# A change to a kernel

A Trainium2 kernel in Tile for eight cores. Each change is traced through the code before it is run; then its result is given, and at the end why.

## The inputs

From the reference program:

~~~python
D_MODEL = 1024
BATCH = 1
SEQ = 2048
DEPTH = 1
CHUNK = 64
N_MIXERS = 2
CONV_WIDTH = 3
N_HEADS = 16
HEAD_DIM = D_MODEL // N_HEADS
LEFT_CHUNKS = 8
BAND = (LEFT_CHUNKS + 1) * CHUNK
MAX_REL_DIST = 256
N_REL = 2 * MAX_REL_DIST + 1
D_FF = (((8 * D_MODEL + 2) // 3 + 255) // 256) * 256
N_CONV_LAYERS = (DEPTH + N_MIXERS - 1) // N_MIXERS
N_ATTN_LAYERS = DEPTH // N_MIXERS
N_ADA = 6
RMS_EPS = 1e-6
NEG_INF = -1e30
kernel_name = "hybrid_conv_chunkattn_sandwich_adaln"
_drawn_inputs = setup_float32
def setup_float32(seed: int = 0) -> dict:
    key = jax.random.key(0)
    ks = jax.random.split(key, 14)
    f32 = jnp.float32
    sd = D_MODEL ** -0.5
    x = jax.random.normal(ks[0], (BATCH, SEQ, D_MODEL), f32)
    c = jax.random.normal(ks[1], (BATCH, D_MODEL), f32)
    ada_w = jax.random.normal(ks[2], (DEPTH, D_MODEL, N_ADA * D_MODEL), f32) * (0.5 * sd)
    ada_b = jax.random.normal(ks[3], (DEPTH, N_ADA * D_MODEL), f32) * 0.02
    norm_gains = 1.0 + 0.02 * jax.random.normal(ks[4], (DEPTH, 4, D_MODEL), f32)
    conv_w_in = jax.random.normal(ks[5], (N_CONV_LAYERS, D_MODEL, 3 * D_MODEL), f32) * sd
    conv_w = jax.random.normal(ks[6], (N_CONV_LAYERS, CONV_WIDTH, D_MODEL), f32) * (CONV_WIDTH ** -0.5)
    conv_w_out = jax.random.normal(ks[7], (N_CONV_LAYERS, D_MODEL, D_MODEL), f32) * sd
    attn_w_qkv = jax.random.normal(ks[8], (N_ATTN_LAYERS, D_MODEL, 3 * D_MODEL), f32) * sd
    attn_rel_bias = jax.random.normal(ks[9], (N_ATTN_LAYERS, N_HEADS, N_REL), f32) * 0.1
    attn_w_out = jax.random.normal(ks[10], (N_ATTN_LAYERS, D_MODEL, D_MODEL), f32) * sd
    ffn_w_gate_up = jax.random.normal(ks[11], (DEPTH, D_MODEL, 2 * D_FF), f32) * sd
    ffn_w_down = jax.random.normal(ks[12], (DEPTH, D_FF, D_MODEL), f32) * (D_FF ** -0.5)
    return {"x": x, "c": c, "ada_w": ada_w, "ada_b": ada_b, "norm_gains": norm_gains,
            "conv_w_in": conv_w_in, "conv_w": conv_w, "conv_w_out": conv_w_out,
            "attn_w_qkv": attn_w_qkv, "attn_rel_bias": attn_rel_bias, "attn_w_out": attn_w_out,
            "ffn_w_gate_up": ffn_w_gate_up, "ffn_w_down": ffn_w_down}
def setup_float32(seed=0):
    import zlib
    import numpy as np
    out = dict(_drawn_inputs(seed))
    spreads = {}
    factors = {'norm_gains': 3.769}
    for name, (base, spread) in spreads.items():
        noise = np.random.default_rng([zlib.crc32(name.encode()), seed]).standard_normal(out[name].shape)
        drawn = base * np.exp(spread * noise) if base else spread * noise
        out[name] = __import__('jax').numpy.asarray(drawn.astype(out[name].dtype))
    for name, factor in factors.items():
        out[name] = (out[name] * factor).astype(out[name].dtype)
    return out
def setup_inputs():
    return {k: jnp.asarray(v).astype(jnp.bfloat16) for k, v in setup_float32(0).items()}
~~~

## The kernel

This version passes the check below.

~~~python
import numpy as np
import ml_dtypes
import concourse.bass as bass
from concourse import mybir
from concourse.kernels.custom_comms.operand import get_peer_info
from concourse.libnrt import PhysicalAddress, logical_to_physical_core_id
ACT = mybir.ActivationFunctionType
ALU = mybir.AluOpType
AX = mybir.AxisListType
BF = mybir.dt.bfloat16
F32 = mybir.dt.float32
EPS = 1e-6
D = 1024
KC = 8
T = 256
FF = 2816
FB = 22
JS = 6
FS = 8
def input_shard_spec():
    return {
        "c": (None, ("core_a", "core_b", "hbm")),
        "ada_w": (None, ("core_a", "core_b", "hbm"), None),
    }
def kernel(tc, ins, outs):
    nc = tc.nc
    x = ins["x"]
    c = ins["c"]
    ada_w = ins["ada_w"]
    ada_b = ins["ada_b"]
    gains = ins["norm_gains"]
    w_in = ins["conv_w_in"]
    w_cv = ins["conv_w"]
    w_o = ins["conv_w_out"]
    w_gu = ins["ffn_w_gate_up"]
    w_dn = ins["ffn_w_down"]
    out = outs[0]
    groups = [list(range(8))]
    mask_dram = nc.inline_tensor(
        np.repeat((np.arange(8) > 0).astype(np.float32), 128).reshape(1024, 1), name="halo_mask")
    ident_dram = nc.inline_tensor(np.eye(128).astype(ml_dtypes.bfloat16), name="ident_bf")
    xr = x[0]
    with (
        tc.tile_pool(name="const", bufs=1) as cp,
        tc.tile_pool(name="w", bufs=24) as wp,
        tc.tile_pool(name="act", bufs=1) as act,
        tc.tile_pool(name="tmp", bufs=4) as tmp,
        tc.tile_pool(name="yp", bufs=2) as yp,
        tc.tile_pool(name="ps", bufs=8, space=bass.MemoryType.PSUM) as ps,
        tc.manual_schedule(engines={mybir.EngineType.PE}),
    ):
        def bank():
            return ps.tile([128, 512], F32, name="bank")
        def after(later, earlier):
            tc.add_manual_dep(
                later.ins, earlier.ins.name,
                mybir.DependencyInfo(mybir.DependencyClass.Sync, mybir.DependencyReason.DATA), reason="load pacing")
        nhalf = cp.tile([128, 1], F32, name="nhalf")
        nc.vector.memset(nhalf[:], -0.5)
        primed = cp.tile([128, 1], F32, name="primed")
        xs = [act.tile([128, D], BF, name=f"x{t}") for t in range(2)]
        xh = act.tile([2, D], BF, name="xh")
        xh2 = act.tile([128, 16], BF, name="xh2")
        ident = cp.tile([128, 128], BF, name="ident")
        hm = cp.tile([128, 1], F32, name="hm")
        rows = cp.tile([13, D], BF, name="rows")
        c_t = cp.tile([128, 1], BF, name="c_t")
        nc.sync.dma_start(c_t[:], c[0, :].rearrange("(p o) -> p o", o=1))
        ada0 = wp.tile([128, 2048], BF, name="wt")
        nc.sync.dma_start(ada0[:], ada_w[0, :, 0:2048])
        with tc.manual_schedule(engines={mybir.EngineType.Activation}):
            nc.scalar.activation(primed[:], nhalf[:], ACT.Silu)
            pid = nc.scalar.partition_id()
            halo_at = (pid * T + 2046) % 2048
            early = nc.scalar.dma_start(xh2[:], xr[bass.ds(halo_at, 2), :].rearrange("t (p f) -> (t p) f", f=16))
            for t in range(2):
                nc.scalar.dma_start(xs[t][:], xr[bass.ds(pid * T + t * 128, 128), :])
            nc.scalar.dma_start(xh[:], xr[bass.ds(halo_at, 2), :])
        with tc.manual_schedule(engines={mybir.EngineType.Pool}):
            nc.gpsimd.dma_start(ident[:], ident_dram[:])
            nc.gpsimd.dma_start(rows[0:6, :], ada_b[0].rearrange("(a d) -> a d", a=6))
            nc.gpsimd.dma_start(rows[6:10, :], gains[0])
            nc.gpsimd.dma_start(rows[10:13, :], w_cv[0])
        chain = []
        DEPTH_Q = 3
        def stream(dst, src):
            one = nc.sync.dma_start(dst, src)
            if len(chain) >= DEPTH_Q:
                after(one, chain[-DEPTH_Q])
            chain.append(one)
            return one
        def load_cols(w, lo):
            wt = wp.tile([128, KC, 256], BF, name="wt")
            stream(wt[:], w[0, :, lo:lo + 256].rearrange("(k p) n -> p k n", p=128))
            return wt
        def load_rows(w, q):
            wt = wp.tile([128, 2, D], BF, name="wt")
            stream(wt[:], w[0, q * 256:(q + 1) * 256, :].rearrange("(k p) n -> p k n", p=128))
            return wt
        def load_ada(lo, n):
            at = wp.tile([128, 2048], BF, name="wt")
            stream(at[:, 0:n * D], ada_w[0, :, lo * D:(lo + n) * D])
            return at
        zeros = cp.tile([128, 512], BF, name="zeros")
        junk = act.tile([128, D], BF, name="junk")
        hT = act.tile([128, KC, T + 2], BF, name="hT")
        zT = act.tile([128, KC, T], BF, name="zT")
        def powr(ss, n):
            rs = tmp.tile([128, 1], F32, name="rs")
            nc.gpsimd.tensor_tensor(rs[:n], ss[:n, 0:1], nhalf[:n], ALU.pow)
            return rs
        def add_eps(ss, n, nsum):
            if nsum == 2:
                nc.vector.tensor_scalar(ss[:n, 0:1], ss[:n, 0:1], ss[:n, 1:2], EPS, ALU.add, ALU.add)
            else:
                nc.vector.tensor_scalar(ss[:n, 0:1], ss[:n, 0:1], EPS, None, ALU.add)
        def rstd(ss, n, nsum):
            add_eps(ss, n, nsum)
            return powr(ss, n)
        def diag(rs, n, name):
            dg = act.tile([128, 128], BF, name=name)
            nc.vector.tensor_scalar(dg[:n, :n], ident[:n, :n], rs[:n], None, ALU.mult)
            return dg
        c_act = cp.tile([128, 1], BF, name="c_act")
        def warm(n):
            pw = bank()
            for _ in range(n):
                nc.tensor.matmul(pw[:], zeros[:, 0:128], zeros[:], start=True, stop=True)
        def exchange(tiles, n, name):
            part = cp.tile([128, n], F32, name=f"part{name}")
            allp = cp.tile([128, 8, n], F32, name=f"allp{name}")
            pp = bank()
            for m in range(n):
                nc.tensor.matmul(pp[:, m:m + 1], tiles[m // 16][:, (m % 16) * 128:(m % 16 + 1) * 128], c_act[:],
                                 start=True, stop=True)
            ev = nc.vector.tensor_copy(part[:], pp[:, 0:n])
            with tc.collective(replica_groups=groups, shared_outs=[allp[:]], sems=1) as cc:
                inc = cc.remote_dma_broadcast_einops(allp[:], part[:], remote_sem=cc.sems[0], repeat="R p f -> S p R f")
                cc.wait_inc(cc.sems[0], inc, acquire=[allp[:]])
            return allp, n, ev
        def total(allp, n, name):
            mod = cp.tile([128, n], F32, name=f"mod{name}")
            nc.vector.tensor_reduce(mod[:], allp[:].rearrange("p r k -> p k r"), AX.X, ALU.add)
            return mod
        def mods(mod, chunk, row, gain, name):
            sh = cp.tile([128, 2, KC], F32, name=f"sh{name}")
            sc = cp.tile([128, KC], F32, name=f"sc{name}")
            nc.vector.tensor_tensor(sh[:], mod[:, chunk * 8:chunk * 8 + 16].rearrange("p (a k) -> p a k", a=2),
                                    cols[:, row:row + 2, :], ALU.add)
            nc.vector.scalar_tensor_tensor(sc[:], sh[:, 1, :], 1.0, cols[:, gain, :], ALU.add, ALU.mult)
            return sh, sc
        with tc.manual_schedule(engines={mybir.EngineType.DVE, mybir.EngineType.Activation}):
            nc.vector.memset(zeros[:], 0.0)
            selh = cp.tile([128, 2], BF, name="selh")
            nc.vector.memset(selh[:], 0.0)
            for t in range(2):
                nc.vector.memset(selh[t * 64:(t + 1) * 64, t:t + 1], 1.0)
            nc.scalar.activation(c_act[:], c_t[:], ACT.Silu)
            nc.scalar.dma_start(hm[:], mask_dram[bass.ds(pid * 128, 128), :])
            warm(9)
            parts = act.tile([128, 4], F32, name="ssparts")
            ssx = act.tile([128, 3], F32, name="ssx")
            rsx = act.tile([128, 3], F32, name="rsx")
            hsq = act.tile([128, 1], F32, name="hsq")
            hsb = act.tile([128, 1], BF, name="hsb")
            nc.vector.memset(ssx[:], 1.0)
            zflat = zT[:].rearrange("p k t -> p (k t)")
            junks = [junk[:, 0:512], junk[:, 512:1024], zflat[:, 0:512], zflat[:, 512:1024]]
            ex0 = exchange([ada0], 16, "0")
            w00 = wp.tile([128, KC, 256], BF, name="wt")
            for q in range(2):
                one = stream(w00[:, q * 4:q * 4 + 4, :],
                             w_in[0, q * 512:(q + 1) * 512, D:D + 256].rearrange("(k p) n -> p k n", p=128))
                after(one, ex0[2] if q else early)
            win = [[w00] + [load_cols(w_in, s * D) for s in (2, 0)]]
            nc.vector.scalar_tensor_tensor(zflat[:, 1024:1040], xh2[:], 1.0 / 1024.0, xh2[:], ALU.mult, ALU.mult,
                                           accum_out=hsq[:])
            nc.vector.tensor_copy(hsb[:], hsq[:])
            hp = bank()
            nc.tensor.matmul(hp[0:2, 0:1], selh[:], hsb[:], start=True, stop=True)
            warm(3)
            def sq_half(t):
                nc.scalar.activation(junks[t], xs[t][:, 0:512], ACT.Square, scale=1.0 / 32.0,
                                     accum_out=parts[:, 2 * t:2 * t + 1])
                nc.vector.scalar_tensor_tensor(junks[2 + t], xs[t][:, 512:], 1.0 / 1024.0, xs[t][:, 512:],
                                               ALU.mult, ALU.mult, accum_out=parts[:, 2 * t + 1:2 * t + 2])
            sq_half(0)
            nc.vector.tensor_scalar(ssx[0:2, 1:2], hp[0:2, 0:1], EPS, None, ALU.add)
            nc.vector.tensor_scalar(ssx[:, 0:1], parts[:, 0:1], parts[:, 1:2], EPS, ALU.add, ALU.add)
            nc.gpsimd.tensor_tensor(rsx[:, 0:2], ssx[:, 0:2], nhalf[:].to_broadcast([128, 2]), ALU.pow)
            sq_half(1)
            nc.vector.tensor_scalar(ssx[:, 2:3], parts[:, 2:3], parts[:, 3:4], EPS, ALU.add, ALU.add)
            nc.gpsimd.tensor_tensor(rsx[:, 2:3], ssx[:, 2:3], nhalf[:], ALU.pow)
            colp = ps.tile([128, KC, 16], BF, name="bank")
            for k in range(KC):
                nc.tensor.transpose(colp[:, k, 0:13], rows[:, k * 128:(k + 1) * 128], ident[0:13, 0:13])
            cols = cp.tile([128, 13, KC], F32, name="cols")
            nc.vector.tensor_copy(cols[:], colp[:, :, 0:13].rearrange("p k r -> p r k"))
            warm(3)
            dg_a = diag(rsx[:, 0:1], 128, "dga")
            dg_h = diag(rsx[0:2, 1:2], 2, "dgh")
            mod0 = total(ex0[0], ex0[1], "0")
            dg_b = diag(rsx[:, 2:3], 128, "dgb")
            sh, sc = mods(mod0, 0, 0, 6, "a")
            xts = [bank() for _ in range(KC)]
            for k in range(KC):
                nc.tensor.matmul(xts[k][:, 2:130], xs[0][:, k * 128:(k + 1) * 128], dg_a[:], start=True, stop=True)
            for k in range(KC):
                nc.tensor.matmul(xts[k][:, 0:2], xh[:, k * 128:(k + 1) * 128], dg_h[0:2, 0:2], start=True, stop=True)
            for k in range(KC):
                nc.tensor.matmul(xts[k][:, 130:258], xs[1][:, k * 128:(k + 1) * 128], dg_b[:], start=True, stop=True)
            for k in range(KC):
                if k % 2:
                    nc.scalar.activation(hT[:, k, :], xts[k][:, 0:T + 2], ACT.Identity, bias=sh[:, 0, k:k + 1],
                                         scale=sc[:, k:k + 1])
                else:
                    nc.vector.tensor_scalar(hT[:, k, :], xts[k][:, 0:T + 2], sc[:, k:k + 1], sh[:, 0, k:k + 1],
                                            ALU.mult, ALU.add)
            pc01 = [bank(), bank()]
            for k in range(KC):
                for j in range(2):
                    nc.tensor.matmul(pc01[j][:, 0:T + 2], w00[:, k, j * 128:(j + 1) * 128], hT[:, k, :],
                                     start=(k == 0), stop=(k == KC - 1))
        us = {}
        zdone = {}
        def conv_mm(j, which, p, lo, hi):
            wl = win[j // 2][which]
            cs = (j % 2) * 128
            a = lo if lo or which == 2 else -2
            for k in range(KC):
                nc.tensor.matmul(p[:, 0:hi - a], wl[:, k, cs:cs + 128], hT[:, k, a + 2:hi + 2],
                                 start=(k == 0), stop=(k == KC - 1))
        def conv_block(j, lo, hi, hook=None):
            banks = [bank(), bank(), bank()]
            for which, p in enumerate(banks):
                if which == 2 and hook is not None:
                    hook()
                conv_mm(j, which, p, lo, hi)
            conv_post(j, lo, hi, *banks)
        def conv_post(j, lo, hi, pc, pv, pb):
            l0 = lo if lo else -2
            n, m = hi - l0, hi - lo
            if lo == 0:
                u = tmp.tile([128, T + 2], BF, name="u")
                us[j] = u
            u = us[j]
            c_sb = tmp.tile([128, T + 2], BF, name="c_sb")
            if lo == 0:
                nc.scalar.copy(c_sb[:, 2:n], pc[:, 2:n])
                nc.scalar.activation(c_sb[:, 0:2], pc[:, 0:2], ACT.Copy, scale=hm[:])
            else:
                nc.scalar.copy(c_sb[:, 0:n], pc[:, 0:n])
            nc.vector.tensor_tensor(u[:, l0 + 2:hi + 2], pv[:, 0:n], c_sb[:, 0:n], ALU.mult)
            t0 = tmp.tile([128, T], F32, name="t0")
            nc.scalar.activation(t0[:, 0:m], u[:, lo + 2:hi + 2], ACT.Copy, scale=cols[:, 12, j:j + 1])
            nc.vector.scalar_tensor_tensor(t0[:, 0:m], u[:, lo + 1:hi + 1], cols[:, 11, j:j + 1], t0[:, 0:m], ALU.mult, ALU.add)
            nc.vector.scalar_tensor_tensor(t0[:, 0:m], u[:, lo:hi], cols[:, 10, j:j + 1], t0[:, 0:m], ALU.mult, ALU.add)
            zdone[j] = nc.vector.tensor_tensor(zT[:, j, lo:hi], pb[:, 0:m], t0[:, 0:m], ALU.mult)
        win.append([load_cols(w_in, s * D + 256) for s in (1, 2, 0)])
        ada12 = [load_ada(2, 2), load_ada(4, 1)]
        win.append([load_cols(w_in, s * D + 512) for s in (1, 2, 0)])
        win.append([load_cols(w_in, s * D + 768) for s in (1, 2, 0)])
        wo = [load_rows(w_o, q) for q in range(4)]
        pv01, pb01 = [bank(), bank()], [bank(), bank()]
        for which, pair in ((1, pv01), (2, pb01)):
            for j in range(2):
                conv_mm(j, which, pair[j], 0, T)
                if which == 2:
                    conv_post(j, 0, T, pc01[j], pv01[j], pb01[j])
        conv_block(2, 0, T)
        box = []
        conv_block(3, 0, T, lambda: box.append(exchange(ada12, 24, "1")))
        ex1 = box[0]
        conv_block(4, 0, T)
        conv_block(5, 0, 128)
        g_ = nc.gpsimd
        def folded(allp):
            for w in (4, 2, 1):
                g_.tensor_tensor(allp[:, 0:w, :], allp[:, 0:w, :], allp[:, w:2 * w, :], ALU.add)
        allp1 = ex1[0]
        folded(allp1)
        mod1 = cp.tile([128, 3, KC], F32, name="mod1")
        g_.tensor_tensor(mod1[:, 0:2, :], allp1[:, 0, 0:16].rearrange("p (a k) -> p a k", a=2), cols[:, 2:4, :], ALU.add)
        g_.tensor_tensor(mod1[:, 2, :], allp1[:, 0, 16:24], cols[:, 4, :], ALU.add)
        sh2 = mod1[:, 1:2, :]
        gbf = cp.tile([128, 2, KC], BF, name="gbf")
        g_.tensor_tensor(gbf[:, 0, :], mod1[:, 0, :], cols[:, 7, :], ALU.mult)
        sc2 = cp.tile([128, KC], F32, name="sc2")
        g_.tensor_scalar(sc2[:], mod1[:, 2, :], 1.0, None, ALU.add)
        g_.tensor_tensor(sc2[:], sc2[:], cols[:, 8, :], ALU.mult)
        conv_block(6, 0, 128)
        G = [act.tile([128, D], BF, name="G0")]
        def gate(gi):
            for hf in range(2):
                pg = bank()
                for q in range(4):
                    k = hf * 4 + q
                    nc.tensor.matmul(pg[:, q * 128:(q + 1) * 128], gbf[:, gi, k:k + 1].to_broadcast([128, 128]), ident[:],
                                     start=True, stop=True)
                nc.scalar.copy(G[gi][:, hf * 512:(hf + 1) * 512], pg[:])
        conv_block(7, 0, 128)
        conv_block(5, 128, T)
        gate(0)
        wgu = []
        for fp in range(11):
            wgu.append([load_cols(w_gu, s * FF + fp * 256) for s in range(2)])
            if fp == 2:
                ada3 = load_ada(5, 1)
        wd = [load_rows(w_dn, q) for q in range(11)]
        def project(src, wt, nk, t, cut=0, between=None):
            halves = [bank(), bank()]
            for ks in (range(0, cut), range(cut, nk)):
                for hf in range(2):
                    for k in ks:
                        nc.tensor.matmul(halves[hf][:], src[:, k, t * 128:(t + 1) * 128],
                                         wt[k // 2][:, k % 2, hf * 512:(hf + 1) * 512],
                                         start=(k == 0), stop=(k == nk - 1))
                    if between is not None and cut and ks.start == 0 and hf == 1:
                        between()
            return halves
        def post(halves, g, resid, dst):
            ss = tmp.tile([128, 2], F32, name="ss")
            yg = yp.tile([128, D], F32, name="yg")
            for hf in range(2):
                s0 = slice(hf * 512, (hf + 1) * 512)
                nc.scalar.activation(junk[:, s0], halves[hf][:], ACT.Square, scale=1.0 / 32.0, accum_out=ss[:, hf:hf + 1])
                if hf == 1:
                    rs = rstd(ss, 128, 2)
                nc.vector.tensor_tensor(yg[:, s0], halves[hf][:], g[:, s0], ALU.mult)
            for hf in range(2):
                s0 = slice(hf * 512, (hf + 1) * 512)
                nc.vector.scalar_tensor_tensor(dst[:, s0], yg[:, s0], rs[:], resid[:, s0], ALU.mult, ALU.add)
        x1s = []
        h2T = act.tile([128, KC, T], BF, name="h2T")
        def mixer_out(t, halves):
            x1 = act.tile([128, D], BF, name=f"x1_{t}")
            post(halves, G[0], xs[t], x1)
            x1s.append(x1)
            ss = tmp.tile([128, 2], F32, name="ss")
            for hf in range(2):
                s0 = slice(hf * 512, (hf + 1) * 512)
                nc.scalar.activation(junk[:, s0], x1[:, s0], ACT.Square, scale=1.0 / 32.0, accum_out=ss[:, hf:hf + 1])
            rs = rstd(ss, 128, 2)
            return x1, diag(rs, 128, f"dgx{t}")
        def mixer_t(t, x1, dg):
            for par in range(2):
                tp = bank()
                for q in range(4):
                    k = 2 * q + par
                    nc.tensor.matmul(tp[:, q * 128:(q + 1) * 128], x1[:, k * 128:(k + 1) * 128], dg[:], start=True, stop=True)
                for q in range(4):
                    k = 2 * q + par
                    dst, src = h2T[:, k, t * 128:(t + 1) * 128], tp[:, q * 128:(q + 1) * 128]
                    if par:
                        nc.scalar.activation(dst, src, ACT.Identity, bias=sh2[:, 0, k:k + 1], scale=sc2[:, k:k + 1])
                    else:
                        nc.vector.tensor_scalar(dst, src, sc2[:, k:k + 1], sh2[:, 0, k:k + 1], ALU.mult, ALU.add)
        hA = project(zT, wo, KC, 0)
        rA = mixer_out(0, hA)
        conv_block(6, 128, T)
        conv_block(7, 128, T)
        hB = project(zT, wo, KC, 1, 5, lambda: mixer_t(0, *rA))
        rB = mixer_out(1, hB)
        aT = act.tile([128, FB, T], BF, name="aT")
        def ffn_block(f, lo, hi):
            wl = wgu[f // 2]
            cs = (f % 2) * 128
            n = hi - lo
            pgu = bank()
            for s in range(2):
                for k in range(KC):
                    nc.tensor.matmul(pgu[:, s * n:(s + 1) * n], wl[s][:, k, cs:cs + 128], h2T[:, k, lo:hi],
                                     start=(k == 0), stop=(k == KC - 1))
            sg = tmp.tile([128, T], BF, name="sg")
            nc.scalar.activation(sg[:, 0:n], pgu[:, 0:n], ACT.Silu)
            fdone[f] = nc.vector.tensor_tensor(aT[:, f, lo:hi], pgu[:, n:2 * n], sg[:, 0:n], ALU.mult)
        fdone = {}
        for f in range(FS):
            if f == FS - 2:
                mixer_t(1, *rB)
            ffn_block(f, 0, 128)
        for f in range(FS):
            ffn_block(f, 128, T)
        ex2 = exchange([ada3], 8, "2")
        for f in range(FS, FB):
            ffn_block(f, 0, T)
        folded(ex2[0])
        gf = cp.tile([128, KC], F32, name="gf")
        g_.tensor_tensor(gf[:], ex2[0][:, 0, :], cols[:, 5, :], ALU.add)
        g_.tensor_tensor(gbf[:, 1, :], gf[:], cols[:, 9, :], ALU.mult)
        gate_dram = nc.dram_tensor("gate_rows", [1, D], BF)
        nc.gpsimd.dma_start(gate_dram[0].rearrange("(k p) -> p k", p=128), gbf[:, 1, :])
        CH = [(0, 2), (64, 2), (128, 4), (160, 4), (192, 4), (224, 4)]
        recv = [act.tile([128, 8, D], BF, name=f"recv{i}") for i in range(2)]
        for rt in recv:
            for q in range(1, 8):
                after(nc.gpsimd.memset(rt[:, q, :], 0.0), fdone[9])
        x1h, Gg = {}, {}
        pair = cp.tile([128, 128], F32, name="pair")
        for h in range(4):
            after(nc.vector.tensor_reduce(pair[:, h * 32:(h + 1) * 32], ident[:].rearrange("p (b m) -> p m b", b=4),
                                          AX.X, ALU.add), fdone[8])
        for i, (t0, g) in enumerate(CH):
            n, w = 128 // g, D // g
            x1h[i] = act.tile([128, w], BF, name=f"x1h{i}")
            if g not in Gg:
                Gg[g] = act.tile([128, w], BF, name=f"Gg{g}")
                for h in range(g):
                    nc.gpsimd.dma_start(Gg[g][h * n:(h + 1) * n, :],
                                        gate_dram[0, h * w:(h + 1) * w].rearrange("(o d) -> o d", o=1).to_broadcast([n, w]))
            for h in range(g):
                after(nc.vector.tensor_copy(x1h[i][h * n:(h + 1) * n, :],
                                            x1s[t0 // 128][t0 % 128:t0 % 128 + n, h * w:(h + 1) * w]), fdone[10])
        epsc = cp.tile([128, 1], F32, name="epsc")
        after(nc.vector.memset(epsc[:], EPS), fdone[8])
        rooted = cp.tile([128, 1], F32, name="rooted")
        after(nc.scalar.activation(rooted[:], epsc[:], ACT.Sqrt), fdone[FB - 1])
        def addr(lg, node):
            return PhysicalAddress.from_phys(logical_to_physical_core_id(lg, node), node_id=node)
        def down_small(i):
            t0, g = CH[i]
            n, w = 128 // g, D // g
            py = [bank() for _ in range(w // 256)]
            for cq in range(w // 256):
                for k in range(FB):
                    for h in range(g):
                        c0 = h * w + cq * 256
                        nc.tensor.matmul(py[cq][h * n:(h + 1) * n, 0:256], aT[:, k, t0:t0 + n],
                                         wd[k // 2][:, k % 2, c0:c0 + 256], start=(k == 0), stop=(k == FB - 1))
            return py
        def post_small(i, py, last):
            t0, g = CH[i]
            w = D // g
            ss = tmp.tile([128, 2], F32, name="ss")
            yg = yp.tile([128, D], F32, name="yg")
            for cq, p in enumerate(py):
                s0 = slice(cq * 256, (cq + 1) * 256)
                nc.scalar.activation(junk[:, s0], p[:, 0:256], ACT.Square, scale=1.0 / 32.0, accum_out=ss[:, cq:cq + 1])
                nc.vector.tensor_tensor(yg[:, s0], p[:, 0:256], Gg[g][:, s0], ALU.mult)
            rt = tmp.tile([128, 1], F32, name="rs")
            if last:
                sp2 = bank()
                nc.tensor.matmul(sp2[:, 0:1], pair[:], ss[:, 0:1], start=True, stop=True)
                nc.scalar.activation(rt[:], sp2[:, 0:1], ACT.Sqrt, bias=epsc[:])
            else:
                if len(py) == 2:
                    nc.vector.tensor_tensor(ss[:, 0:1], ss[:, 0:1], ss[:, 1:2], ALU.add)
                m = 64
                while m >= 128 // g:
                    for lo in range(0, 128, 2 * m):
                        nc.vector.tensor_copy(ss[lo:lo + m, 1:2], ss[lo + m:lo + 2 * m, 0:1])
                        nc.vector.tensor_copy(ss[lo + m:lo + 2 * m, 1:2], ss[lo:lo + m, 0:1])
                    nc.vector.tensor_tensor(ss[:, 0:1], ss[:, 0:1], ss[:, 1:2], ALU.add)
                    m //= 2
                nc.scalar.activation(rt[:], ss[:, 0:1], ACT.Sqrt, bias=epsc[:])
            o = act.tile([128, w], BF, name=f"oc{i}")
            nc.vector.reciprocal(rt[:], rt[:])
            nc.vector.scalar_tensor_tensor(o[:], yg[:, 0:w], rt[:], x1h[i][:], ALU.mult, ALU.add)
            return o
        orow = out[0].rearrange("(r t) d -> r t d", r=8)
        with tc.collective(replica_groups=groups, shared_outs=[rt[:] for rt in recv], sems=8) as cc:
            def gather(i, o, pieces):
                t0, g = CH[i]
                n, w = 128 // g, D // g
                rt = recv[t0 // 128][t0 % 128:t0 % 128 + n]
                for h in range(g):
                    nc.vector.tensor_copy(rt[:, 0, h * w:(h + 1) * w], o[h * n:(h + 1) * n, :])
                orows = orow[:, t0:t0 + n, :]
                engines = [mybir.EngineType.Pool, mybir.EngineType.SP]
                for arm in tc.SwitchCoreId(engines, n=128):
                    r = arm.logical % 8
                    node = arm.node_id_4
                    base = arm.logical - r
                    root = addr(base, node)
                    if r == 0:
                        if i == 0:
                            cc.wait_entry_barrier(synchronizes=[recv[0][:]])
                        cnt = sum(bin(get_peer_info(addr(base + q, node), root).peer_dma_mask).count("1")
                                  for q in range(1, 8))
                        for sem, lo, hi in pieces:
                            cr = slice(lo * w, hi * w)
                            cc.wait_inc(cc.sems[sem], cnt * (hi - lo), acquire=[rt[:, 1:8, cr]])
                            nc.sync.dma_start(orows[:, :, cr].rearrange("r t c -> t r c"), rt[:, :, cr])
                    else:
                        info = get_peer_info(arm.pa, root)
                        for sem, lo, hi in pieces:
                            for h in range(lo, hi):
                                cc.remote_dma(rt[:, r, h * w:(h + 1) * w], o[h * n:(h + 1) * n, :],
                                              remote_sem=cc.sems[sem], pid=info.peer_pid,
                                              routing_id=info.peer_routing_id, dma_engine_mask=info.peer_dma_mask)
            for i, (t0, g) in enumerate(CH):
                last = i == len(CH) - 1
                o = post_small(i, down_small(i), last)
                gather(i, o, [(i, 0, 2), (i + 1, 2, 3), (i + 2, 3, 4)] if last else [(i, 0, g)])
~~~

## The check

Each version is built for the chip and then run in the instruction-level simulator with its race detector on. The run must end, and the outputs must be finite and agree with the reference within bounds. A version can fail by a data race, a semaphore race, a deadlock, NaN or inf, wrong values, a read of memory that it has not written, or a refusal by the build. The simulator fills memory that was never written with NaN and refuses most reads of bytes that still belong to an earlier tile. Tile gives a tile its slot at its first write; tiles of one tag take their slots in the order in which the code first writes them, while other ready work may be reordered; a deadlock over slots is found when the kernel is built.

## Change 1, to the kernel above

~~~diff
--- before.py
+++ after.py
@@ -157,7 +157,7 @@
                 nc.vector.memset(selh[t * 64:(t + 1) * 64, t:t + 1], 1.0)
             nc.scalar.activation(c_act[:], c_t[:], ACT.Silu)
             nc.scalar.dma_start(hm[:], mask_dram[bass.ds(pid * 128, 128), :])
-            warm(9)
+            warm(8)
             parts = act.tile([128, 4], F32, name="ssparts")
             ssx = act.tile([128, 3], F32, name="ssx")
             rsx = act.tile([128, 3], F32, name="rsx")
@@ -165,7 +165,6 @@
             hsb = act.tile([128, 1], BF, name="hsb")
             nc.vector.memset(ssx[:], 1.0)
             zflat = zT[:].rearrange("p k t -> p (k t)")
-            junks = [junk[:, 0:512], junk[:, 512:1024], zflat[:, 0:512], zflat[:, 512:1024]]
             ex0 = exchange([ada0], 16, "0")
             w00 = wp.tile([128, KC, 256], BF, name="wt")
             for q in range(2):
@@ -179,18 +178,14 @@
             hp = bank()
             nc.tensor.matmul(hp[0:2, 0:1], selh[:], hsb[:], start=True, stop=True)
             warm(3)
-            def sq_half(t):
-                nc.scalar.activation(junks[t], xs[t][:, 0:512], ACT.Square, scale=1.0 / 32.0,
-                                     accum_out=parts[:, 2 * t:2 * t + 1])
-                nc.vector.scalar_tensor_tensor(junks[2 + t], xs[t][:, 512:], 1.0 / 1024.0, xs[t][:, 512:],
-                                               ALU.mult, ALU.mult, accum_out=parts[:, 2 * t + 1:2 * t + 2])
-            sq_half(0)
-            nc.vector.tensor_scalar(ssx[0:2, 1:2], hp[0:2, 0:1], EPS, None, ALU.add)
-            nc.vector.tensor_scalar(ssx[:, 0:1], parts[:, 0:1], parts[:, 1:2], EPS, ALU.add, ALU.add)
-            nc.gpsimd.tensor_tensor(rsx[:, 0:2], ssx[:, 0:2], nhalf[:].to_broadcast([128, 2]), ALU.pow)
-            sq_half(1)
-            nc.vector.tensor_scalar(ssx[:, 2:3], parts[:, 2:3], parts[:, 3:4], EPS, ALU.add, ALU.add)
-            nc.gpsimd.tensor_tensor(rsx[:, 2:3], ssx[:, 2:3], nhalf[:], ALU.pow)
+            nc.scalar.activation(junk[:], xs[0][:], ACT.Square, scale=1.0 / 32.0, accum_out=ssx[:, 0:1])
+            nc.vector.tensor_copy(ssx[0:2, 1:2], hp[0:2, 0:1])
+            nc.vector.scalar_tensor_tensor(zflat[:, 0:640], xs[1][:, 0:640], 1.0 / 1024.0, xs[1][:, 0:640],
+                                           ALU.mult, ALU.mult, accum_out=parts[:, 0:1])
+            nc.scalar.activation(junk[:, 0:384], xs[1][:, 640:], ACT.Square, scale=1.0 / 32.0, accum_out=parts[:, 1:2])
+            nc.gpsimd.tensor_scalar(rsx[:, 0:2], ssx[:, 0:2], EPS, -0.5, ALU.add, ALU.pow)
+            nc.vector.tensor_tensor(ssx[:, 2:3], parts[:, 0:1], parts[:, 1:2], ALU.add)
+            nc.gpsimd.tensor_scalar(rsx[:, 2:3], ssx[:, 2:3], EPS, -0.5, ALU.add, ALU.pow)
             colp = ps.tile([128, KC, 16], BF, name="bank")
             for k in range(KC):
                 nc.tensor.transpose(colp[:, k, 0:13], rows[:, k * 128:(k + 1) * 128], ident[0:13, 0:13])
~~~

### Trace

1. The hunks in order.
   - `warm(9)` becomes `warm(8)`: one fewer dummy matmul into one PSUM tile of tag `bank`.
   - The list `junks` is deleted: four scratch views, two in `junk` and two in `zflat`.
   - `sq_half` is deleted, along with its two calls, three DVE `tensor_scalar` adds of EPS and two Pool `tensor_tensor` pows.
   - In their place come an ACT square of `xs[0]` with its sum into `ssx[:, 0:1]`, a DVE copy of `hp` into `ssx[0:2, 1:2]`, and a DVE square of `xs[1][:, 0:640]` into `parts[:, 0:1]`.
   - They are followed by an ACT square of `xs[1][:, 640:]` into `parts[:, 1:2]`, a DVE add into `ssx[:, 2:3]`, and two Pool `tensor_scalar` ops with add and pow.
   - No pool tag, DMA, semaphore or collective is altered.

2. `warm(n)` takes `pw = bank()` once and runs n matmuls, each `start=True, stop=True`, with `zeros` as both operands. Eight trips write the same bank eight times. Nothing reads `pw`. The tile count of tag `bank` stays at one for this call, so the order of first writes over the 8 slots is unchanged.

3. Are removed names still used? `junks` appears only in its own definition and in `sq_half`. `sq_half` is called only at the two deleted lines. `nhalf` remains in `primed` and in `powr`, and its memset stays. `parts` is still `[128, 4]`, but columns 2 and 3 are now never written. The only read of `parts` is `parts[:, 0:1], parts[:, 1:2]`, so no unwritten column is read.

4. Shapes and bytes.
   - `junk[:]` is 1024 wide, as is `xs[0][:]`.
   - `zflat` is KC × T = 8 × 256 = 2048 wide, so `zflat[:, 0:640]` is inside it and matches `xs[1][:, 0:640]`.
   - `xs[1][:, 640:]` has 1024 − 640 = 384 columns, matching `junk[:, 0:384]`.
   - Together 640 + 384 cover all 1024 columns once.

5. Values. The ACT square with scale 1/32 gives x²/1024 per element, and the DVE form `(x * 1/1024) * x` gives the same. So `ssx[:, 0:1]` is the mean square of row tile 0, and `parts` column 0 plus column 1 is the mean square of row tile 1. EPS used to be added on DVE once per column. Now `tensor_scalar(..., EPS, -0.5, ALU.add, ALU.pow)` computes (ss + 1e-6)^(−0.5), with EPS added once. The halo sum in `hp` comes from `hsq`, already scaled by 1/1024, and `selh` sums 64 partitions for each of the two tokens. It is copied plainly and receives its EPS on Pool. All three columns match the old formula.

6. Does Pool read unwritten cells of `ssx[:, 0:2]`? Column 1 is written by DVE only on partitions 0 and 1. Partitions 2 to 127 hold 1.0 from `nc.vector.memset(ssx[:], 1.0)`, which is kept. The pow there gives about 1, and only `rsx[0:2, 1:2]` is consumed, in `dg_h`. Column 0 is fully written by the ACT sum. Column 2 is fully written by the DVE add before the second pow.

7. Does the ACT sum add to the 1.0 that the memset left in column 0? In the old code `parts` had no memset, yet its ACT sums were used. Had the output added to old contents, it would have read never-written bytes, which the check does not pass. Hence the sum output replaces its destination. The later `ss[:, hf:hf + 1]` sums go into fresh `tmp` tiles in the same way.

8. Ordering of `ssx`.
   - The memset is on DVE and the ACT sum follows on another engine. This is a write after a write on one tile, and the dependency tracker sees both.
   - The DVE copy writes column 1, which is disjoint from column 0.
   - The first Pool op reads columns 0 and 1, so it depends on the ACT sum and the DVE copy.
   - The DVE add of column 2 is disjoint from Pool's read of columns 0 and 1. Pool's second op depends on that add.

   Every edge is carried by tiles, so the generated waits cover them.

9. Scratch reuse. ACT writes `junk[:]` and then `junk[:, 0:384]`, a write over a write on the same in-order engine. Nobody reads either, and the overlap is tracked. On the DVE side, `zflat[:, 1024:1040]` was written earlier for `hsq`, and `zflat[:, 0:640]` is disjoint from it. Later, `zT[:, j, lo:hi]` for j = 0, 1, 2 overwrites columns 0 to 639 through DVE products. Those overlap columns of the same `zT` tile, so they are ordered, and matmuls read `zT` only after them. The leftover squares never reach `project`.

10. Could the pinned orders of DVE and ACT close a cycle?
    - DVE: the `ex0` copy, `hsq`, `hsb`, the `hp` copy (waits for the PE matmul that needs `hsb`, already earlier), the 640-wide square, then the add, which waits for ACT's 384-wide sum.
    - ACT: Silu, the `hm` DMA, the square of `xs[0]` (waits for its load and the memset), then the 384-wide square, which waits for its load and, over `junk`, for the square before it.
    - ACT waits on nothing late in DVE. PE's `hp` matmul needs `selh` and `hsb`, and neither depends on Pool.
    - Pool's pows feed `dg_a`, `dg_h` and `dg_b`, which come later in DVE order.

    The graph runs one way.

11. PSUM access. The copy `nc.vector.tensor_copy(ssx[0:2, 1:2], hp[0:2, 0:1])` reads fp32 from PSUM with DVE, the same bytes the removed `tensor_scalar` read. PE's next work, `warm(3)`, writes a different `bank` tile. `hp` is released after this one reader, as before. No Pool op touches PSUM: `ssx` and `rsx` are SBUF tiles.

12. Engine rules for the new operands.
    - The DVE square has both inputs at partition 0 of `xs[1]`, and the DVE add has both at partition 0 of `parts`. No input pair starts in different quadrants.
    - Its sum output is fp32, so no low-precision accumulation arises.
    - On Pool, `tensor_scalar` already appears as `g_.tensor_scalar(sc2[:], mod1[:, 2, :], 1.0, None, ALU.add)`, and pow on Pool is used in `tensor_tensor`. The new form joins the two with fp32 immediates. The Trainium skill does not say whether Pool takes pow as the second op of a scalar instruction; no printed line forbids it. This is the residual doubt.

13. Between the two Pool ops, Q7 cores are not held to each other by program order, as the Trainium skill's GPSIMD engine reference states. The second op reads `ssx[:, 2:3]` and writes `rsx[:, 2:3]`, neither produced by the first, and each core keeps to its own partitions. Nothing crosses cores.

14. Weighing. Coverage of columns, scaling, EPS, initialisation and ordering all close. The riskiest new access is Pool's read of `ssx[:, 0:2]`, fed by ACT, DVE and the memset; it is closed by the kept line `nc.vector.memset(ssx[:], 1.0)` and by the tile dependencies on both writers. The remaining risk is a refusal of add-then-pow on Pool, which nothing printed supports. The forecast is that the version passes.

Verdict before the run: it passes the check (chance of passing: 88 in 100).

### Result

The version was refused by the build.

~~~text
AssertionError: tensor_scalar on nc.gpsimd: op0=add and op1=pow must each be one of bypass, add, subtract, mult, max, min, is_equal, is_gt, is_ge, is_le, is_lt, the Pool engine's TENSOR_SCALAR op set (neuron-cc: NCC_IXCG966 "Instruction engine check failed (Pool)"; a bit-vector op pair is a Vector-engine-only form there, NCC_IBIR766). not_equal and the bit-vector ops run on nc.vector.tensor_scalar; divide, pow, mod and abs_max on neither engine's tensor_scalar
~~~

## Trying a fix

The message refuses a `tensor_scalar` on `nc.gpsimd` with op0=add and op1=pow: pow is outside Pool's listed op set, and by its last clause neither engine's `tensor_scalar` takes it. Change 1 set this off with two lines of that form, into `rsx[:, 0:2]` and `rsx[:, 2:3]`; step 12 left the question as a doubt. No other printed `tensor_scalar` uses pow. `powr` and the replaced lines use it in Pool's `tensor_tensor`, where the exponent is the tile `nhalf`. One repair is to supply the EPS add and that pow as separate instructions. Moving the line to DVE would not help. Keeping both instructions on Pool leaves the sums in `ssx` bare and keeps the new split of work, whereas adding EPS on DVE would restore removed lines.

~~~diff
--- before.py
+++ after.py
@@ -184,7 +184,9 @@
                                            ALU.mult, ALU.mult, accum_out=parts[:, 0:1])
             nc.scalar.activation(junk[:, 0:384], xs[1][:, 640:], ACT.Square, scale=1.0 / 32.0, accum_out=parts[:, 1:2])
-            nc.gpsimd.tensor_scalar(rsx[:, 0:2], ssx[:, 0:2], EPS, -0.5, ALU.add, ALU.pow)
+            nc.gpsimd.tensor_scalar(rsx[:, 0:2], ssx[:, 0:2], EPS, None, ALU.add)
+            nc.gpsimd.tensor_tensor(rsx[:, 0:2], rsx[:, 0:2], nhalf[:].to_broadcast([128, 2]), ALU.pow)
             nc.vector.tensor_tensor(ssx[:, 2:3], parts[:, 0:1], parts[:, 1:2], ALU.add)
-            nc.gpsimd.tensor_scalar(rsx[:, 2:3], ssx[:, 2:3], EPS, -0.5, ALU.add, ALU.pow)
+            nc.gpsimd.tensor_scalar(rsx[:, 2:3], ssx[:, 2:3], EPS, None, ALU.add)
+            nc.gpsimd.tensor_tensor(rsx[:, 2:3], rsx[:, 2:3], nhalf[:], ALU.pow)
             colp = ps.tile([128, KC, 16], BF, name="bank")
             for k in range(KC):
~~~

Both forms already stand in the passing kernel: add with None for `sc2`, and pow of a tensor by `nhalf`. Each pow reads `rsx` columns that the add before it wrote on the same partitions, an edge that Tile tracks; no tile is added. EPS still enters each column once. The main risk is a second fault in change 1's other lines that the refusal hid, but their shapes and orders close, so a pass is likely. Chance of passing: 93 in 100.

The patched version passed the check.

The run confirms that this build accepts add and pow once they are separate Pool instructions, and that the rest of change 1 passes with them; the patched version was not run on a chip. The patch cures the fault for the check and adds no order beyond what the split needs. It gives up the fusion: four Pool instructions stand where change 1 had two. The two replacements, both in one hunk, were run together, so neither was run alone.

## Why change 1 failed

Each op of a Pool `tensor_scalar` must belong to that instruction's own set, and the refusal is where this rule comes from. The form alone decides the case; no shape, value or order matters. Before the change, EPS went in through a DVE `tensor_scalar`, and Pool took the power in a `tensor_tensor`, with `nhalf` as its exponent. That division kept these lines legal.

On a chip. The build refuses this version, so no program exists and nothing reaches a chip.

The trace in hindsight. Step 12 reached the exact place and let it go: "The new form joins the two with fp32 immediates", then "no printed line forbids it". It took add in a Pool `tensor_scalar` and pow in a Pool `tensor_tensor` as support for add-then-pow in one instruction, but each instruction has its own op set.

The printed code gave a hint. `powr` and both removed Pool lines feed pow its exponent as the memset tile `nhalf`, whose only other use is the priming activation. EPS was added separately on DVE, although one scalar instruction, had it been allowed, would have done the add and the power together. The only Pool `tensor_scalar` in the passing kernel uses `ALU.add` alone. This suggests the fault rather than proves it.

Step 14 noted that nothing printed supports a refusal; that lack was no evidence that the form is accepted, and it called for a lower chance. The shapes in step 4 and the values in step 5 hold, and the patched version passed with them.

To carry over. When a change writes a Pool `tensor_scalar`, with one op or two, check each op against that instruction's own op set; pow accepted in a Pool `tensor_tensor` does not make it legal there.
